# A change to a kernel

A Trainium2 kernel in raw Bass. Each change is traced through the code before it is run; then its result is given, and at the end why.

## The inputs

From the reference program:

~~~python
D_MODEL = 1024
BATCH = 1
SEQ = 512
DEPTH = 2
N_EVEN = (DEPTH + 1) // 2
N_ODD = DEPTH // 2
M_WIDTH = D_MODEL // 2
M_HEADS = 4
M_HEAD_DIM = M_WIDTH // M_HEADS
M_CONV = 4
QKV_BLOCK = 4
M_CHUNK = 64
S_WIDTH = D_MODEL // 2
S_GROUP = 16
S_GROUPS = S_WIDTH // S_GROUP
S_STATE = 64
DT_MIN = 1e-3
DT_MAX = 1e-1
IN_EVEN = 2 * M_WIDTH + S_WIDTH
MIX_EVEN = M_WIDTH + S_WIDTH
H_EXPAND = 128
H_HEADS = D_MODEL // H_EXPAND
H_WIDTH = H_HEADS * H_EXPAND
H_CHUNK = 64
IN_ODD = 4 * H_WIDTH
D_FF = -(-8 * D_MODEL // (3 * 256)) * 256
EPS = 1e-6
GRID_W = 64
CHUNK = 128
Q_BLOCK = 128
N_HEADS = 8
N_KV_HEADS = 2
HEAD_DIM = 64
GQA_GROUP = N_HEADS // N_KV_HEADS
ATTN_WIDTH = N_HEADS * HEAD_DIM
KV_WIDTH = N_KV_HEADS * HEAD_DIM
SG_HEADS = 8
SG_HEAD_DIM = 64
SG_WIDTH = SG_HEADS * SG_HEAD_DIM
MIX_WIDTH = ATTN_WIDTH + SG_WIDTH
IN_WIDTH = ATTN_WIDTH + 2 * KV_WIDTH + 2 * SG_WIDTH
D_FF_2 = 2816
CONV_W = 3
ROPE_THETA = 10000.0
_drawn_inputs = setup_inputs
def setup_inputs(seed=0):
    out = dict(first_inputs(seed))
    for name, value in second_inputs(seed + 1).items():
        if name != "x":
            out[name + "_2"] = value
    return out
def setup_inputs(seed=0):
    import zlib
    import numpy as np
    out = dict(_drawn_inputs(seed))
    spreads = {}
    factors = {'ab_conv_b': 3.871,
     'ab_a_re': 8.0,
     'ab_b_glu': 8.0,
     'c_lb_raw': 7.497,
     'q_norm_g_2': 7.096,
     'k_norm_g_2': 7.112,
     'sg_norm_g_2': 6.507,
     'sg_b_2': 3.343,
     'conv_b_2': 5.971}
    for name, (base, spread) in spreads.items():
        noise = np.random.default_rng([zlib.crc32(name.encode()), seed]).standard_normal(out[name].shape)
        drawn = base * np.exp(spread * noise) if base else spread * noise
        out[name] = __import__('jax').numpy.asarray(drawn.astype(out[name].dtype))
    for name, factor in factors.items():
        out[name] = (out[name] * factor).astype(out[name].dtype)
    return out
~~~

## The kernel

This version passes the check below. Parts that the changes do not touch are left out, as marked.

~~~python
from contextlib import ExitStack, contextmanager
import numpy as np
import concourse.bass as bass
from concourse import mybir
F32 = mybir.dt.float32
F32R = mybir.dt.float32r
ALU = mybir.AluOpType
ACT = mybir.ActivationFunctionType
AX = mybir.AxisListType
P = 128
SEQ = 512
D = 1024
KD = D // P
TT = SEQ // P
# ... lines 15 to 20 stand in the diff
SLAB_K = 8
DOWN = [8, 8, KF - 16]
M_HEADS = 4
# ... lines 24 to 28 left out
HEAD = 64
# ... lines 30 to 38 left out
    at = 0
# ... lines 40 to 49 left out
def constants():
# ... lines 51 to 61 left out
    swap = (k[:, None] == (k[None, :] + HEAD) % P).astype(np.float32)
# ... lines 63 to 70 left out
    cos = np.cos(ang).astype(np.float32)
    sin = (np.sin(ang) * np.where(upper, 1, -1)[:, None]).astype(np.float32)
    partner = np.where(upper, k - 16, k + 16)
    turn = (k[:, None] == partner[None, :]).astype(np.float32)
# ... lines 75 to 77 left out
class Count:
    def __init__(self):
        self.seen, self.shift = {}, {}
    def __call__(self, sem, by=1):
# ... lines 82 to 85 left out
        return value if sem.name not in self.shift else self.shift[sem.name] + value
    @contextmanager
    def loop(self, eng, times, per):
        before = dict(self.seen)
# ... lines 90 to 92 left out
        self.shift = {}
        turn = {k: v - before.get(k, 0) for k, v in self.seen.items() if v != before.get(k, 0)}
# ... lines 95 to 98 left out
def program(nc, a, upto):
    ctx = ExitStack()
    with ctx:
# ... lines 102 to 109 left out
        def sem(name):
            return ctx.enter_context(nc.semaphore(name))
        w_raw = place("w_raw", [P, RING, SLAB_K, P])
        w_hi = place("w_hi", [P, RING, SLAB_K, P], F32R)
# ... lines 114 to 116 left out
        h_hi = place("h_hi", [P, KD, SEQ], F32R)
        h_lo = place("h_lo", [P, KD, SEQ], F32R)
# ... lines 119 to 124 left out
        shifted, ident, ones = lead[:, 0:2 * P], lead[:, P:2 * P], lead[:, 2 * P:3 * P]
# ... lines 126 to 131 left out
        swap = early[:, 1312:1440]
        sign = early[:, 1440:1441]
        eps = place("eps", [P, 1])
# ... lines 135 to 138 left out
        tmp = place("tmp", [P, 4, SEQ])
        small = place("small", [P, 256])
# ... lines 141 to 144 left out
        def m(name, shape, kb, dt=F32):
            assert M0 + 1024 * kb + 4 * int(np.prod(shape[1:])) <= M1, name
            return place(name, shape, dt, at=M0 + int(1024 * kb))
# ... lines 148 to 212 left out
        c_i = m("c_i", [P, SEQ], 84)
        c_o = m("c_o", [P, SEQ], 86)
        late = m("late", [P, 2 * SEQ + 2 * P], 0)
# ... lines 216 to 236 stand in the diff
        bank_free = [sem(f"bank{b}_free") for b in range(8)]
        raw_full = [sem(f"raw{s}_full") for s in range(RING)]
        hi_done = sem("hi_done")
        lo_done = sem("lo_done")
        slab_done = sem("slab_done")
        lead_in, x_in, early_in, rows_in = sem("lead_in"), sem("x_in"), sem("early_in"), sem("rows_in")
        s5_in_sem, lstm_in = sem("s5_in"), sem("lstm_in")
        x_turned, x_ready = sem("x_turned"), sem("x_ready")
        par_turned, par_ready = sem("par_turned"), sem("par_ready")
        eps_ready = sem("eps_ready")
        sq_ready, sum_ready, stat_ready, std_ready = (sem(k) for k in ("sq_ready", "sum_ready", "stat_ready", "std_ready"))
        inv_ready, scale_ready, pool_step = sem("inv_ready"), sem("scale_ready"), sem("pool_step")
        h_ready, hid_ready, evac_ready = sem("h_ready"), sem("hid_ready"), sem("evac_ready")
        act_for_dve, dve_for_act = sem("ffn_scalar_to_vector"), sem("ffn_vector_to_scalar")
        vector_step = sem("vector_step")
        scalar_step = sem("scalar_step")
# ... lines 253 to 259 stand in the diff
        def cols(w):
            return w.rearrange("(k p) n -> p k n", p=P)
        SIZE = {"ab_in": 12, "ab_glu": 4, "ab_out": 8, "ffn1": 44, "ffn2": 24, "c_in": 32, "c_out": 8,
# ... lines 263 to 269 left out
        def col(name, i=0):
            c = ROWS[name] + i
            return par[:, c:c + 1]
# ... lines 273 to 276 left out
        def _(sp):
# ... lines 278 to 294 left out
            def plain(w, tiles):
                w = cols(w)
                def turn(i):
# ... lines 298 to 300 left out
            def pairs(w, v, at):
                w, v = cols(w), cols(v)
                def turn(i):
# ... lines 304 to 307 left out
            def deep(w):
                w = cols(w)
                def turn(i):
# ... lines 311 to 324 left out
                plain(a["c_w_out"][0], 8)
            def ffn(i):
                pairs(a["ffn_w1"][i], a["ffn_w3"][i], 0)
# ... lines 328 to 334 stand in the diff
                pairs(a["w_up_2"][i], a["w_up_2"][i], D_FF)
                deep(a["w_down_2"][i])
            for part in [ab, lambda: ffn(0), c, lambda: ffn(1), lambda: gated(0), lambda: conv_ffn(0),
# ... lines 338 to 345 left out
        def _(pool):
# ... lines 347 to 356 left out
            def twice(src, first):
                r, b = first % P, first // P
                for h in range(2):
                    pool.dma_start(rows[r:r + src.shape[0], b, HEAD * h:HEAD * h + HEAD], src).then_inc(rows_in, 16)
# ... lines 361 to 421 left out
            for i in range(2):
# ... lines 423 to 429 left out
                for h in range(8):
                    pool.dma_start(sgb[HEAD * (h % 2):HEAD * (h % 2) + HEAD, h // 2],
                                   a["sg_b_2"][i, h].partition_broadcast(HEAD)).then_inc(late_in, 16)
# ... lines 433 to 438 left out
        def _(pe):
            n = Count()
            at = {"slab": 0, "bank": 0}
            def take(b):
                pe.wait_ge(bank_free[b], n(bank_free[b]))
                return bank[b]
            def product(hi, lo, slabs, tiles, last=None):
                for _ in range(tiles):
                    out = take(at["bank"] % RING)
                    kt = 0
                    for many in slabs:
                        s = at["slab"] % RING
                        pe.wait_ge(lo_done, n(lo_done))
                        for k in range(many):
                            if last and kt == sum(slabs) - 1:
                                pe.wait_ge(*last)
                            for w, v in ((w_hi, hi), (w_lo, hi), (w_hi, lo)):
                                mm = nc.tensor.matmul(out[:], w[:, s, k], v[:, kt],
                                                      start=(kt == 0 and w is w_hi and v is hi),
                                                      stop=(kt == sum(slabs) - 1 and v is lo))
                            kt += 1
                        mm.then_inc(slab_done, 1)
                        at["slab"] += 1
                    at["bank"] += 1
            def products(hi, lo, slabs, tiles, last=None):
                times = tiles // RING
                per = [(lo_done, RING * len(slabs))] + [(bank_free[b], 1) for b in range(RING)]
                if times == 1:
                    product(hi, lo, slabs, RING, last)
                    return
                with n.loop(pe, times, per):
# ... lines 470 to 487 stand in the diff
            def from_h(tiles):
                group(h_hi, h_lo)
                product(h_hi, h_lo, [KD], -(GROUP - tiles) % RING)
                if tiles - GROUP >= RING:
                    products(h_hi, h_lo, [KD], (tiles - GROUP) // RING * RING)
            def sums(squares, tiles):
                out = take(4)
                if tiles == KD:
                    pe.wait_ge(sum_ready, n(sum_ready))
                    n(sq_ready, KD - 1)
                    terms = [sq_sum[:], squares[:, KD - 1]]
                else:
                    terms = [squares[:, k] for k in range(tiles)]
                pe.wait_ge(sq_ready, n(sq_ready, 1 if tiles == KD else tiles))
                for t in range(TT):
                    for k, term in enumerate(terms):
                        mm = nc.tensor.matmul(out[:, t:t + 1], term[:, t * P:(t + 1) * P], ones[:, 0:1], start=(k == 0),
                                              stop=(k == len(terms) - 1))
                mm.then_inc(stat_ready, 1)
                out = take(5)
                pe.wait_ge(inv_ready, n(inv_ready))
                for t in range(TT):
                    mm = nc.tensor.matmul(out[:, t * P:(t + 1) * P], inv[:, t:t + 1].to_broadcast([P, P]), ident,
                                          start=True, stop=True)
                mm.then_inc(scale_ready, 1)
# ... lines 513 to 520 left out
            for b in range(ROW_BLOCKS):
                out = take(4 + b % 4)
                r = block_rows(b)
                nc.tensor.transpose(out[:, 0:r], rows[0:r, b], ident[0:r, 0:r]).then_inc(par_turned, 1)
# ... lines 525 to 620 left out
                    nc.tensor.matmul(out[:], ones, lstm_t[:, 2], start=True, stop=True).then_inc(lstm["pe_to_vector"], 1)
                    out = take(3)
                    pe.wait_ge(lstm["scalar_to_pe"], n(lstm["scalar_to_pe"]))
                    nc.tensor.matmul(out[:], ones, lstm_t[:, 0], start=True, stop=True).then_inc(lstm["pe_to_scalar"], 1)
# ... lines 625 to 643 left out
            def c():
# ... lines 645 to 647 left out
                with n.loop(pe, C_HEADS, per):
# ... lines 649 to 654 left out
                    pe.wait_ge(hgrn["vector_to_pe"], n(hgrn["vector_to_pe"]))
# ... lines 656 to 662 left out
                    mm.then_inc(hgrn["pe_to_vector"], 1)
# ... lines 664 to 669 left out
                    mm.then_inc(hgrn["pe_to_vector"], 1)
                    out = take(2)
                    pe.wait_ge(hgrn["vector_to_pe"], n(hgrn["vector_to_pe"], 2))
# ... lines 673 to 681 left out
                    nc.tensor.matmul(out[:], ones, c_o[:], start=True, stop=True).then_inc(hgrn["pe_to_scalar"], 1)
                pe.wait_ge(h_ready, n(h_ready, C_HEADS))
                products(h_hi, h_lo, [8], 8)
# ... lines 685 to 757 stand in the diff
                down()
            for part in [ab, lambda: ffn(0), c, lambda: ffn(1), lambda: gated(0), lambda: conv_ffn(0),
                         lambda: gated(1), lambda: conv_ffn(1)][:upto]:
                part()
            pe.wait_ge(x_ready, KD * (1 + upto))
            for t in range(TT):
                for v in range(2):
                    out = take(4 + (2 * t + v) % 4)
                    for k in range(4):
                        mm = nc.tensor.transpose(out[:, k * P:(k + 1) * P], x[:, 4 * v + k, t * P:(t + 1) * P], ident)
                    mm.then_inc(out_turned, 1)
        @block.scalar
        def _(act):
            n = Count()
            at = {"split": 0, "bank": 0}
            def split():
                if at["split"] < N_SLABS:
                    s = at["split"] % RING
                    act.wait_ge(raw_full[s], n(raw_full[s], 16))
                    nc.scalar.activation(w_hi[:, s], w_raw[:, s], ACT.Copy).then_inc(hi_done, 1)
# ... lines 778 to 796 left out
            def squares(src, dst, wait=None):
                for k in range(src.shape[1]):
                    if wait is not None:
                        act.wait_ge(wait, n(wait))
                    nc.scalar.activation(dst[:, k], src[:, k], ACT.Square).then_inc(sq_ready, 1)
# ... lines 802 to 925 left out
            def c():
                e = small[:, 0:16]
                act.wait_ge(hgrn["vector_to_scalar"], n(hgrn["vector_to_scalar"]))
                nc.scalar.activation(e, e, ACT.Exp).then_inc(hgrn["scalar_to_vector"], 1)
# ... lines 930 to 941 left out
                with n.loop(act, C_HEADS, [(hgrn["vector_to_scalar"], 2), (hgrn["pe_to_scalar"], 4)]) as h:
                    nc.scalar.activation(c_i[:].unsqueeze(1), ic[:, bass.ds(h, 1)], ACT.Copy).then_inc(hgrn["scalar_to_pe"], 1)
                    act.wait_ge(hgrn["vector_to_scalar"], n(hgrn["vector_to_scalar"]))
                    nc.scalar.activation(c_f[:], c_f[:], ACT.Ln).then_inc(hgrn["scalar_to_vector"], 1)
                    act.wait_ge(hgrn["vector_to_scalar"], n(hgrn["vector_to_scalar"]))
                    nc.scalar.activation(c_e[:], c_b[:], ACT.Exp)
                    nc.scalar.activation(tmp[:, 0], c_d[:], ACT.Exp)
                    nc.scalar.activation(tmp[:, 1], c_d[:], ACT.Exp, scale=-1.0).then_inc(hgrn["scalar_to_vector"], 1)
                    act.wait_ge(hgrn["pe_to_scalar"], n(hgrn["pe_to_scalar"]))
                    nc.scalar.activation(c_it[:].rearrange("p t w -> p (t w)"), bank[4][:], ACT.Copy).then_inc(bank_free[4], 1)
                    act.wait_ge(hgrn["pe_to_scalar"], n(hgrn["pe_to_scalar"]))
                    nc.scalar.activation(c_kt[:].rearrange("p t w -> p (t w)"), bank[5][:], ACT.Copy).then_inc(bank_free[5], 1)
                    act.drain().then_inc(hgrn["scalar_to_pe"], 1)
                    act.wait_ge(hgrn["pe_to_scalar"], n(hgrn["pe_to_scalar"]))
                    nc.scalar.activation(c_o[:], bank[2][:], ACT.Square).then_inc(hgrn["scalar_to_pe"], 1)
                    act.wait_ge(hgrn["pe_to_scalar"], n(hgrn["pe_to_scalar"]))
                    nc.scalar.activation(tmp[:, 2], bank[3][:], ACT.Sqrt, bias=eps[:, 0:1], scale=1.0 / P)\
                        .then_inc(hgrn["scalar_to_vector"], 1)
                leave(y_mix, sq_mix, 1)
            def gated(i):
# ... lines 962 to 1016 stand in the diff
                load_root()
                def body(i):
                    for t in range(RING):
# ... lines 1020 to 1022 left out
                        if sq is not None:
                            act.wait_ge(x_ready, n(x_ready))
                        split()
                        if sq is not None:
                            k = bass.ds(i * RING + t, 1)
                            nc.scalar.activation(sq[:, k], x[:, k], ACT.Square).then_inc(sq_ready, 1)
                turns(2, RING * slabs, body, [(x_ready, RING)] if sq is not None else [])
                at["bank"] += KD
            def conv_ffn(i):
# ... lines 1032 to 1034 left out
                def body(j):
                    for p in range(2):
                        for v in range(2):
                            slab()
                            k = j * 2 + (p + v * KF + base)
                            nc.scalar.activation(tmp[:, 2 * p + v], bank[(first + 2 * p + v) % RING][:], ACT.Identity,
                                                 scale=col_at("up_conv", k + 2 * KF), bias=col_at("up_conv", k + 6 * KF))\
# ... lines 1042 to 1056 left out
        def _(dve):
# ... lines 1058 to 1076 left out
            def step(ins):
                ins.then_inc(vector_step, 1)
                n(vector_step)
            def settle(s=vector_step):
                dve.wait_ge(s, n.now(s))
            def own(ins, s):
                ins.then_inc(s, 1)
                n(s)
            def flag(s):
                dve.drain().then_inc(s, 1)
            def tt(out, x0, x1, op):
                step(nc.vector.tensor_tensor(out, x0, x1, op))
# ... lines 1089 to 1107 left out
            def normal_h(src, gain, k0=0):
                inverse()
                for k in range(0, src.shape[1], 2):
                    ts_ = [tmp[:, (k + j) % 4] for j in range(2)]
                    for j in range(2):
                        stt(ts_[j], src[:, k + j], col(gain[0], gain[1] + k + j), bank[5][:], ALU.mult, ALU.mult)
                    settle()
                    parts_of_h(ts_, k0 + k)
                flag(bank_free[5])
# ... lines 1117 to 1127 left out
            def only_split(slabs):
                for _ in range(slabs):
                    split()
                    n(slab_done)
# ... lines 1132 to 1136 left out
            def s5_prepare():
# ... lines 1138 to 1167 left out
                nc.vector.tensor_scalar(v[5], v[5], PI_IN, -PI_IN, ALU.min, ALU.max).then_inc(prep["vector_to_scalar"], 1)
# ... lines 1169 to 1209 left out
                for m_ in (1, 2, 4):
# ... lines 1211 to 1214 left out
                    a_, b_ = slice(1, m_ + 1), slice(m_ + 1, 2 * m_ + 1)
# ... lines 1216 to 1233 left out
                nc.vector.tensor_tensor(s5_q[:], s5_q[:], s5_big[:], ALU.add).then_inc(prep["vector_to_pe"], 1)
# ... lines 1235 to 1240 left out
                nc.vector.tensor_tensor(s5_out[:], s5_out[:], s5_big[:], ALU.subtract).then_inc(prep["vector_to_scalar"], 1)
# ... lines 1242 to 1433 left out
            def c():
# ... lines 1435 to 1466 left out
                with n.loop(dve, C_HEADS, per) as h:
# ... lines 1468 to 1476 left out
                    nc.vector.tensor_tensor(c_d[:].rearrange("p (c t) -> p c t", c=chunk), b3,
                                            b3[:, :, C_CHUNK - 1:C_CHUNK].to_broadcast([P, chunk, C_CHUNK]), ALU.subtract)\
                        .then_inc(hgrn["vector_to_scalar"], 1)
# ... lines 1480 to 1486 left out
                    dve.wait_ge(hgrn["pe_to_vector"], n(hgrn["pe_to_vector"]))
# ... lines 1488 to 1491 left out
                    dve.wait_ge(hgrn["pe_to_vector"], n(hgrn["pe_to_vector"]))
# ... lines 1493 to 1509 left out
                    ts(h_hi[:, k], tmp[:, 0:1], 1.0, None, ALU.mult, None)
                    settle()
                    own(nc.vector.tensor_tensor(h_lo[:, k], tmp[:, 0:1], h_hi[:, k].bitcast(F32), ALU.subtract), h_ready)
                    settle(h_ready)
                leave(1)
# ... lines 1515 to 1589 stand in the diff
                def body(i):
                    for t in range(RING):
                        only_split(slabs - 1)
# ... lines 1593 to 1595 left out
                        own(nc.vector.tensor_tensor(x[:, k], x[:, k], bank[b][:].unsqueeze(1), ALU.add), x_ready)
# ... lines 1597 to 1599 left out
                at["bank"] += KD
            def conv_ffn(i):
# ... lines 1602 to 1604 left out
                def body(j):
                    for p in range(2):
                        only_split(2)
                        for v in range(2):
# ... lines 1609 to 1614 left out
                            ins = nc.vector.scalar_tensor_tensor(c_[:, 0:SEQ - 1], bank[b][:, 1:SEQ],
# ... lines 1616 to 1682 left out
~~~

## The check

Each version is built for the chip and then run in the instruction-level simulator with its race detector on. The run must end, and the outputs must be finite and agree with the reference within bounds. A version can fail by a data race, a semaphore race, a deadlock, NaN or inf, wrong values, a read of memory that it has not written, or a refusal by the build. The simulator fills memory that was never written with NaN and refuses most reads of bytes that still belong to an earlier tile.

## Change 1, to the kernel above

~~~diff
--- before.py
+++ after.py
@@ -15,6 +15,9 @@
 D_FF = 2816
 KF = D_FF // P
 EPS = 1e-6
+UNITS = 8 * TT
+MIX_AT = (8, 12, 16, 20)
+IN_ORDER = [4, 5, 0, 1, 2, 3, 10, 11, 12, 13, 6, 7, 8, 9]
 RING = 4
 AHEAD = 4
 GROUP = 3
@@ -216,21 +219,29 @@
         cos, sin = late[:, 0:SEQ], late[:, SEQ:2 * SEQ]
         turn, halves = late[:, 2 * SEQ:2 * SEQ + P], late[:, 2 * SEQ + P:2 * SEQ + 2 * P]
         qa = m("qa", [P, 5, SEQ], 6)
-        k_swap = m("k_swap", [P, SEQ], 84)
         va = m("va", [P, SEQ], 16)
         ua = m("ua", [P, 4, SEQ], 18)
         vva = m("vva", [P, 4, SEQ], 26)
         v_tok = m("v_tok", [P, TT, P], 34)
         vv_tok = m("vv_tok", [P, TT, SEQ], 36)
         sgw = m("sgw", [P, 8, P], 44)
+        mixed = m("mixed", [P, SEQ], 44)
         sgw_t = m("sgw_t", [P, 8, P], 48)
         sgb = m("sgb", [P, 4, P], 52)
         sgn = m("sgn", [P, SEQ], 54)
-        prob = m("prob", [P, 2, SEQ], 56)
-        prob_t = m("prob_t", [P, TT, SEQ], 60)
-        oa = m("oa", [P, 4, SEQ], 68)
-        g_t = m("g_t", [P, 4, SEQ], 76)
-        g_small = small[:, 64:128]
+        k_pad = m("k_pad", [P, 4, SEQ], 56)
+        prob = tmp
+        prob_t = [m("prob_t0", [P, TT, SEQ], 64), m("prob_t1", [P, TT, SEQ], 26)]
+        qk_sq = m("qk_sq", [P, 5, SEQ], 72)
+        oa = m("oa", [P, 4, SEQ], 72)
+        oa_sq = m("oa_sq", [P, 4, SEQ], 80)
+        ua_sq = m("ua_sq", [P, 4, SEQ], 36)
+        head_dev = small[:, 64:64 + 40]
+        gate_dev = small[:, 104:104 + 32]
+        top_score = small[:, 136:140]
+        shift = small[:, 140:144]
+        total = small[:, 144:148]
+        share = small[:, 148:152]
         bank = [ctx.enter_context(nc.psum_tensor(f"bank{b}", [P, 512], F32)) for b in range(8)]
         us_dram = nc.dram_tensor("us_dram", [4 * P, STEP, CH], F32, kind="Internal").ap()
         ys_dram = nc.dram_tensor("ys_dram", [4 * P, STEP, CH], F32, kind="Internal").ap()
@@ -253,7 +264,15 @@
         def five(name):
             return {k: sem(f"{name}_{k}") for k in ("pe_to_vector", "pe_to_scalar", "vector_to_pe",
                                                      "scalar_to_pe", "vector_to_scalar", "scalar_to_vector")}
-        prep, s5, lstm, hgrn, att = five("prep"), five("s5"), five("lstm"), five("hgrn"), five("att")
+        prep, s5, lstm, hgrn = five("prep"), five("s5"), five("lstm"), five("hgrn")
+        qk_squared, qk_summed, qk_rooted, qk_inverted, qk_spread, qk_normal, qk_partner, k_turned, q_turned = (
+            sem(f"qk_{k}") for k in ("squared", "summed", "rooted", "inverted", "spread", "normal", "partner", "k", "q"))
+        k_swapped, v_in, v_turned, v_copied = (sem(k) for k in ("k_swapped", "v_in", "v_turned", "v_copied"))
+        vv_in, sgw_turned, sgw_copied, vv_turned, vv_copied, vv_summed, vv_rooted, vv_normal, gate_mixed, gated_ready = (
+            sem(k) for k in ("vv_in", "sgw_turned", "sgw_copied", "vv_turned", "vv_copied", "vv_summed", "vv_rooted",
+                             "vv_normal", "gate_mixed", "gated_ready"))
+        score_ready, max_ready, exp_ready, prob_ready, prob_turned, prob_copied, head_done = (
+            sem(k) for k in ("score_ready", "max_ready", "exp_ready", "prob_ready", "prob_turned", "prob_copied", "head_done"))
         us_stored, us_loaded, ys_stored, ys_loaded = (sem(k) for k in ("us_stored", "us_loaded", "ys_stored", "ys_loaded"))
         late_in, us_ready, ys_ready = sem("late_in"), sem("us_ready"), sem("ys_ready")
         out_turned, out_ready, out_stored = sem("out_turned"), sem("out_ready"), sem("out_stored")
@@ -328,7 +347,7 @@
                 deep(a["ffn_w2"][i])
             def gated(i):
                 w = cols(a["w_in_2"][i])
-                for t in range(14):
+                for t in IN_ORDER:
                     load(w[:, :, t * P:(t + 1) * P])
                 plain(a["w_o_2"][i], 8)
             def conv_ffn(i):
@@ -470,18 +489,18 @@
                     product(hi, lo, slabs, RING, last)
                 at["slab"] += (times - 1) * RING * len(slabs)
                 at["bank"] += (times - 1) * RING
-            def group(hi, lo):
+            def group(hi, lo, order=range(KD)):
                 outs = [take((at["bank"] + t) % RING) for t in range(GROUP)]
-                for k in range(KD):
+                for j, k in enumerate(order):
                     pe.wait_ge(h_ready, n(h_ready))
                     for t in range(GROUP):
                         s = (at["slab"] + t) % RING
-                        if k == 0:
+                        if j == 0:
                             pe.wait_ge(lo_done, n(lo_done))
                         for w, v in ((w_hi, hi), (w_lo, hi), (w_hi, lo)):
-                            mm = nc.tensor.matmul(outs[t][:], w[:, s, k], v[:, k], start=(k == 0 and w is w_hi and v is hi),
-                                                  stop=(k == KD - 1 and v is lo))
-                        if k == KD - 1:
+                            mm = nc.tensor.matmul(outs[t][:], w[:, s, k], v[:, k], start=(j == 0 and w is w_hi and v is hi),
+                                                  stop=(j == KD - 1 and v is lo))
+                        if j == KD - 1:
                             mm.then_inc(slab_done, 1)
                 at["slab"] += GROUP
                 at["bank"] += GROUP
@@ -685,73 +704,100 @@
                 sums(sq_mix, KD)
             def gated(i):
                 sums(sq_ffn if i else sq_in, KD)
-                from_h(14)
+                group(h_hi, h_lo)
+                product(h_hi, h_lo, [KD], 4)
+                out = take(4)
+                pe.wait_ge(qk_squared, n(qk_squared, 5))
                 pe.wait_ge(late_in, n(late_in, 16 * 11))
+                for t in range(TT):
+                    for j in range(5):
+                        c = 2 * (5 * t + j)
+                        mm = nc.tensor.matmul(out[:, c:c + 2], qk_sq[:, j, t * P:(t + 1) * P], halves[:, 0:P:HEAD],
+                                              start=True, stop=True)
+                mm.then_inc(qk_summed, 1)
+                product(h_hi, h_lo, [KD], 1)
+                pe.wait_ge(qk_inverted, n(qk_inverted))
+                for j in (4, 0, 1, 2, 3):
+                    out = take(4 + j % 4)
+                    for t in range(TT):
+                        for hh in range(2):
+                            c = 2 * (5 * t + j) + hh
+                            mm = nc.tensor.matmul(out[HEAD * hh:HEAD * hh + HEAD, t * P:(t + 1) * P],
+                                                  head_dev[:, c:c + 1].to_broadcast([P, HEAD]), ident, start=True, stop=True)
+                    mm.then_inc(qk_spread, 1)
+                product(h_hi, h_lo, [KD], 1)
+                for j in (4, 0, 1, 2, 3):
+                    out = take(4 + j % 4)
+                    pe.wait_ge(qk_normal, n(qk_normal))
+                    nc.tensor.matmul(out[:], turn, qa[:, j], start=True, stop=True).then_inc(qk_partner, 1)
+                product(h_hi, h_lo, [KD], 1)
+                out = take(4)
+                pe.wait_ge(k_turned, n(k_turned))
+                nc.tensor.matmul(out[:], swap, qa[:, 4], start=True, stop=True).then_inc(k_swapped, 1)
+                out = take(5)
+                pe.wait_ge(v_in, n(v_in))
+                for t in range(TT):
+                    mm = nc.tensor.transpose(out[:, t * P:(t + 1) * P], va[:, t * P:(t + 1) * P], ident)
+                mm.then_inc(v_turned, 1)
                 for v in range(2):
-                    out = take(4 + v)
+                    out = take(6 + v)
                     for h in range(4):
                         mm = nc.tensor.transpose(out[:, h * P:(h + 1) * P], sgw[:, 4 * v + h], ident)
-                    mm.then_inc(att["pe_to_scalar"], 1)
-                pe.wait_ge(att["scalar_to_pe"], n(att["scalar_to_pe"]))
-                out = take(6)
+                    mm.then_inc(sgw_turned, 1)
+                product(h_hi, h_lo, [KD], 1)
+                pe.wait_ge(vv_in, n(vv_in))
                 for t in range(TT):
-                    mm = nc.tensor.transpose(out[:, t * P:(t + 1) * P], va[:, t * P:(t + 1) * P], ident)
-                mm.then_inc(att["pe_to_scalar"], 1)
-                for t in range(TT):
-                    out = take((7, 4, 5, 6)[t])
+                    out = take(4 + t)
                     for f in range(4):
                         mm = nc.tensor.transpose(out[:, f * P:(f + 1) * P], vva[:, f, t * P:(t + 1) * P], ident)
-                    mm.then_inc(att["pe_to_scalar"], 1)
-                for t in range(5):
-                    out = take(4 + 2 * (t % 2))
-                    pe.wait_ge(att["scalar_to_pe"], n(att["scalar_to_pe"]))
-                    nc.tensor.matmul(out[:], halves, g_t[:, t % 2], start=True, stop=True).then_inc(att["pe_to_scalar"], 1)
-                    out = take(5 + 2 * (t % 2))
-                    pe.wait_ge(att["vector_to_pe"], n(att["vector_to_pe"]))
-                    nc.tensor.matmul(out[:], turn, qa[:, t], start=True, stop=True).then_inc(att["pe_to_vector"], 1)
-                pe.wait_ge(att["vector_to_pe"], n(att["vector_to_pe"]))
-                out = take(6)
-                nc.tensor.matmul(out[:], swap, qa[:, 4], start=True, stop=True).then_inc(att["pe_to_vector"], 1)
-                for j in range(4):
-                    out = take(j)
+                    mm.then_inc(vv_turned, 1)
+                product(h_hi, h_lo, [KD], 3)
+                def scores(u):
+                    h, t = u // TT, u % TT
+                    out = take(2 + u % 3)
+                    nc.tensor.matmul(out[:], qa[:, h // 2, t * P:(t + 1) * P], k_pad[:, 2 * (h // 4) + h % 2],
+                                     start=True, stop=True).then_inc(score_ready, 1)
+                def mix(j):
+                    out = take(5)
                     if j == 0:
-                        pe.wait_ge(att["vector_to_pe"], n(att["vector_to_pe"]))
+                        pe.wait_ge(vv_normal, n(vv_normal))
+                        pe.wait_ge(sgw_copied, n(sgw_copied))
                     for t in range(TT):
                         for hh in range(2):
                             mm = nc.tensor.matmul(out[HEAD * hh:HEAD * hh + HEAD, t * P:(t + 1) * P],
                                                   vv_tok[:, t, (2 * j + hh) * HEAD:(2 * j + hh + 1) * HEAD],
                                                   sgw_t[:, 2 * j + hh], start=True, stop=True)
-                    mm.then_inc(att["pe_to_vector"], 1)
-                def scores(u):
-                    h, t = u // TT, u % TT
-                    r = HEAD * (h % 2)
-                    keys = qa[r:r + HEAD, 4] if h // 4 == h % 2 else k_swap[r:r + HEAD]
-                    out = take(4 + u % 2)
-                    nc.tensor.matmul(out[:], qa[r:r + HEAD, h // 2, t * P:(t + 1) * P], keys, start=True, stop=True)\
-                        .then_inc(att["pe_to_vector"], 1)
+                    mm.then_inc(gate_mixed, 1)
+                def values(h):
+                    r, b = HEAD * (h % 2), (h // 2) % 2
+                    out = take(b) if h % 2 == 0 else bank[b]
+                    pe.wait_ge(prob_copied, n(prob_copied, TT))
+                    for s in range(TT):
+                        mm = nc.tensor.matmul(out[r:r + HEAD, :], v_tok[:, s, HEAD * (h // 4):HEAD * (h // 4) + HEAD],
+                                              prob_t[h % 2][:, s], start=(s == 0), stop=(s == TT - 1))
+                    mm.then_inc(head_done, 1)
+                pe.wait_ge(q_turned, n(q_turned))
+                pe.wait_ge(v_copied, n(v_copied))
                 scores(0)
-                for u in range(8 * TT):
-                    h, t = u // TT, u % TT
-                    if u + 1 < 8 * TT:
-                        scores(u + 1)
+                scores(1)
+                for u in range(UNITS):
+                    if u + 2 < UNITS:
+                        scores(u + 2)
                     out = take(6 + u % 2)
-                    pe.wait_ge(att["vector_to_pe"], n(att["vector_to_pe"]))
+                    pe.wait_ge(prob_ready, n(prob_ready))
                     for s in range(TT):
-                        mm = nc.tensor.transpose(out[:, s * P:(s + 1) * P], prob[:, u % 2, s * P:(s + 1) * P], ident)
-                    mm.then_inc(att["pe_to_scalar"], 1)
-                    if t == TT - 1:
-                        if h % 2 == 0:
-                            o = take(h // 2)
-                        r = HEAD * (h % 2)
-                        pe.wait_ge(att["scalar_to_pe"], n(att["scalar_to_pe"]))
-                        for s in range(TT):
-                            mm = nc.tensor.matmul(o[r:r + HEAD, :], v_tok[:, s, HEAD * (h // 4):HEAD * (h // 4) + HEAD],
-                                                  prob_t[:, s], start=(s == 0), stop=(s == TT - 1))
-                        mm.then_inc(att["pe_to_scalar"], 1)
-                for v in range(2):
-                    sums(g_t, 4)
-                pe.wait_ge(h_ready, n(h_ready, KD))
-                products(h_hi, h_lo, [8], 8)
+                        mm = nc.tensor.transpose(out[:, s * P:(s + 1) * P], prob[:, u % 4, s * P:(s + 1) * P], ident)
+                    mm.then_inc(prob_turned, 1)
+                    if u % TT == 1 and u > TT:
+                        values(u // TT - 1)
+                    if u in MIX_AT:
+                        mix(MIX_AT.index(u))
+                values(7)
+                sums(ua_sq, 4)
+                sums(oa_sq, 4)
+                group(h_hi, h_lo, (4, 5, 6, 7, 0, 1, 2, 3))
+                product(h_hi, h_lo, [KD], 1)
+                products(h_hi, h_lo, [KD], 4)
             def conv_ffn(i):
                 sums(sq_in, KD)
                 from_h(2 * KF)
@@ -962,55 +1008,64 @@
                 if i == 0:
                     squares(x, sq_in, x_ready)
                 deviation(D)
-                for t in range(14):
+                for t in IN_ORDER:
+                    if t == IN_ORDER[6]:
+                        act.wait_ge(qk_summed, n(qk_summed))
+                        nc.scalar.activation(head_dev, bank[4][:, 0:40], ACT.Sqrt, bias=eps[:, 0:1], scale=1.0 / HEAD)\
+                            .then_inc(qk_rooted, 1)
                     slab()
                     b = turned_bank()
-                    dst = qa[:, t] if t < 5 else va[:] if t == 5 else ua[:, t - 6] if t < 10 else vva[:, t - 10]
-                    nc.scalar.activation(dst, bank[b][:], ACT.Copy if t < 6 else ACT.Gelu_apprx_tanh).then_inc(bank_free[b], 1)
-                act.drain().then_inc(att["scalar_to_pe"], 1)
-                for v in range(2):
-                    act.wait_ge(att["pe_to_scalar"], n(att["pe_to_scalar"]))
-                    nc.scalar.activation(sgw_t[:, 4 * v:4 * v + 4].rearrange("p h w -> p (h w)"), bank[4 + v][:], ACT.Copy)\
-                        .then_inc(bank_free[4 + v], 1)
-                act.wait_ge(att["pe_to_scalar"], n(att["pe_to_scalar"]))
-                nc.scalar.activation(v_tok[:].rearrange("p t w -> p (t w)"), bank[6][:], ACT.Copy).then_inc(bank_free[6], 1)
-                for t in range(TT):
-                    b = (7, 4, 5, 6)[t]
-                    act.wait_ge(att["pe_to_scalar"], n(att["pe_to_scalar"]))
-                    nc.scalar.activation(vv_tok[:, t], bank[b][:], ACT.Copy).then_inc(bank_free[b], 1)
-                act.drain().then_inc(att["scalar_to_vector"], 1)
-                for t in range(5):
-                    nc.scalar.activation(g_t[:, t % 2], qa[:, t], ACT.Square).then_inc(att["scalar_to_pe"], 1)
-                    act.wait_ge(att["pe_to_scalar"], n(att["pe_to_scalar"]))
-                    nc.scalar.activation(g_t[:, 2 + t % 2], bank[4 + 2 * (t % 2)][:], ACT.Sqrt, bias=eps[:, 0:1], scale=1.0 / HEAD)\
-                        .then_inc(att["scalar_to_vector"], 1)
-                act.wait_ge(att["vector_to_scalar"], n(att["vector_to_scalar"]))
-                nc.scalar.activation(g_small[:, 0:32], g_small[:, 0:32], ACT.Sqrt, bias=eps[:, 0:1], scale=1.0 / HEAD)\
-                    .then_inc(att["scalar_to_vector"], 1)
+                    if t < 5:
+                        nc.scalar.activation(qk_sq[:, t], bank[b][:], ACT.Square).then_inc(qk_squared, 1)
+                        nc.scalar.activation(qa[:, t], bank[b][:], ACT.Copy).then_inc(bank_free[b], 1)
+                    elif t == 5:
+                        nc.scalar.activation(va[:], bank[b][:], ACT.Copy).then_inc(bank_free[b], 1)
+                        act.drain().then_inc(v_in, 1)
+                    else:
+                        dst = ua[:, t - 6] if t < 10 else vva[:, t - 10]
+                        nc.scalar.activation(dst, bank[b][:], ACT.Gelu_apprx_tanh).then_inc(bank_free[b], 1)
+                    if t == 13:
+                        act.drain().then_inc(vv_in, 1)
+                        act.wait_ge(v_turned, n(v_turned))
+                        nc.scalar.activation(v_tok[:].rearrange("p t w -> p (t w)"), bank[5][:], ACT.Copy).then_inc(bank_free[5], 1)
+                        act.drain().then_inc(v_copied, 1)
+                        for v in range(2):
+                            act.wait_ge(sgw_turned, n(sgw_turned))
+                            nc.scalar.activation(sgw_t[:, 4 * v:4 * v + 4].rearrange("p h w -> p (h w)"), bank[6 + v][:],
+                                                 ACT.Copy).then_inc(bank_free[6 + v], 1)
+                        act.drain().then_inc(sgw_copied, 1)
+                    if t == 6:
+                        for v in range(TT):
+                            act.wait_ge(vv_turned, n(vv_turned))
+                            nc.scalar.activation(vv_tok[:, v], bank[4 + v][:], ACT.Copy).then_inc(bank_free[4 + v], 1)
+                        act.drain().then_inc(vv_copied, 1)
+                act.wait_ge(vv_summed, n(vv_summed))
+                nc.scalar.activation(gate_dev, gate_dev, ACT.Sqrt, bias=eps[:, 0:1], scale=1.0 / HEAD).then_inc(vv_rooted, 1)
                 def exps(u):
-                    act.wait_ge(att["vector_to_scalar"], n(att["vector_to_scalar"]))
-                    nc.scalar.activation(prob[:, u % 2], bank[4 + u % 2][:], ACT.Exp, bias=g_small[:, 34 + u % 2:35 + u % 2],
-                                         scale=HEAD ** -0.5, accum_out=g_small[:, 36 + u % 2:37 + u % 2])\
-                        .then_inc(att["scalar_to_vector"], 1)
+                    act.wait_ge(max_ready, n(max_ready))
+                    nc.scalar.activation(prob[:, u % 4], bank[2 + u % 3][:], ACT.Exp, bias=shift[:, u % 4:u % 4 + 1],
+                                         scale=HEAD ** -0.5, accum_out=total[:, u % 4:u % 4 + 1]).then_inc(exp_ready, 1)
+                def head_out(j):
+                    act.wait_ge(head_done, n(head_done, 2))
+                    nc.scalar.activation(oa_sq[:, j], bank[j % 2][:], ACT.Square).then_inc(sq_ready, 1)
+                    nc.scalar.activation(oa[:, j], bank[j % 2][:], ACT.Copy).then_inc(bank_free[j % 2], 1)
                 exps(0)
-                for u in range(8 * TT):
+                for u in range(UNITS):
+                    if u + 1 < UNITS:
+                        exps(u + 1)
                     h, t = u // TT, u % TT
-                    if u + 1 < 8 * TT:
-                        exps(u + 1)
-                    act.wait_ge(att["pe_to_scalar"], n(att["pe_to_scalar"]))
-                    nc.scalar.activation(prob_t[:, :, t * P:(t + 1) * P], bank[6 + u % 2][:].rearrange("p (s w) -> p s w", s=TT),
+                    act.wait_ge(prob_turned, n(prob_turned))
+                    nc.scalar.activation(prob_t[h % 2][:, :, t * P:(t + 1) * P], bank[6 + u % 2][:].rearrange("p (s w) -> p s w", s=TT),
                                          ACT.Copy).then_inc(bank_free[6 + u % 2], 1)
-                    if t == TT - 1:
-                        act.drain().then_inc(att["scalar_to_pe"], 1)
-                        act.wait_ge(att["pe_to_scalar"], n(att["pe_to_scalar"]))
-                        if h % 2:
-                            nc.scalar.activation(oa[:, h // 2], bank[h // 2][:], ACT.Copy).then_inc(bank_free[h // 2], 1)
-                act.drain().then_inc(scalar_step, 1)
-                act.wait_ge(scalar_step, n(scalar_step))
-                squares(oa, g_t)
+                    act.drain().then_inc(prob_copied, 1)
+                    if t == 2 and h % 2 == 0 and h:
+                        head_out(h // 2 - 1)
+                    if u - 4 in MIX_AT:
+                        j = MIX_AT.index(u - 4)
+                        act.wait_ge(gated_ready, n(gated_ready))
+                        nc.scalar.activation(ua_sq[:, j], ua[:, j], ACT.Square).then_inc(sq_ready, 1)
                 deviation(4 * P)
-                act.wait_ge(att["vector_to_scalar"], n(att["vector_to_scalar"]))
-                squares(ua, g_t)
+                head_out(3)
                 deviation(4 * P)
                 stay(1, sq_in)
             def stay(slabs, sq):
@@ -1515,75 +1570,93 @@
                 add_normal(y_mix, 40)
             def gated(i):
                 normal_h(x, ("attn_norm", 8 * i))
-                only_split(14)
-                at["bank"] += 14
+                for v, half in enumerate((slice(HEAD, P), slice(0, HEAD), slice(HEAD, P), slice(0, HEAD))):
+                    step(nc.vector.memset(k_pad[half, v], 0.0))
+                only_split(6)
+                dve.wait_ge(qk_rooted, n(qk_rooted))
+                own(nc.vector.reciprocal(head_dev, head_dev), qk_inverted)
+                flag(bank_free[4])
+                only_split(1)
                 dve.wait_ge(late_in, 16 * 11 * (i + 1))
-                dve.wait_ge(att["scalar_to_vector"], n(att["scalar_to_vector"]))
-                for t in range(5):
-                    dve.wait_ge(att["scalar_to_vector"], n(att["scalar_to_vector"]))
-                    flag(bank_free[4 + 2 * (t % 2)])
-                    step(nc.vector.reciprocal(tmp[:, 0], g_t[:, 2 + t % 2]))
-                    settle()
-                    nc.vector.scalar_tensor_tensor(qa[:, t], qa[:, t], col("q_norm" if t < 4 else "k_norm", i), tmp[:, 0],
-                                                   ALU.mult, ALU.mult).then_inc(att["vector_to_pe"], 1)
-                    dve.wait_ge(att["pe_to_vector"], n(att["pe_to_vector"]))
-                    tt(tmp[:, 1], bank[5 + 2 * (t % 2)][:], sin, ALU.mult)
-                    tt(qa[:, t], qa[:, t], cos, ALU.mult)
-                    settle()
-                    flag(bank_free[5 + 2 * (t % 2)])
-                    tt(qa[:, t], qa[:, t], tmp[:, 1], ALU.add)
-                settle()
-                flag(att["vector_to_pe"])
-                dve.wait_ge(att["pe_to_vector"], n(att["pe_to_vector"]))
-                step(nc.vector.tensor_copy(k_swap[:], bank[6][:]))
-                settle()
-                flag(bank_free[6])
+                for j in (4, 0, 1, 2, 3):
+                    dve.wait_ge(qk_spread, n(qk_spread))
+                    own(nc.vector.scalar_tensor_tensor(qa[:, j], qa[:, j], col("q_norm" if j < 4 else "k_norm", i),
+                                                       bank[4 + j % 4][:], ALU.mult, ALU.mult), qk_normal)
+                    flag(bank_free[4 + j % 4])
+                only_split(1)
+                settle(qk_normal)
+                for place_, j in enumerate((4, 0, 1, 2, 3)):
+                    a_, b = tmp[:, place_ % 4], 4 + j % 4
+                    dve.wait_ge(qk_partner, n(qk_partner))
+                    tt(a_, bank[b][:], sin, ALU.mult)
+                    tt(qa[:, j], qa[:, j], cos, ALU.mult)
+                    settle()
+                    flag(bank_free[b])
+                    if j == 4:
+                        own(nc.vector.tensor_tensor(qa[:, j], qa[:, j], a_, ALU.add), k_turned)
+                    else:
+                        tt(qa[:, j], qa[:, j], a_, ALU.add)
+                    if j == 0:
+                        settle(k_turned)
+                        step(nc.vector.tensor_copy(k_pad[0:HEAD, 0], qa[0:HEAD, 4]))
+                        step(nc.vector.tensor_copy(k_pad[HEAD:P, 3], qa[HEAD:P, 4]))
+                        only_split(1)
+                    if j == 2:
+                        only_split(1)
+                dve.wait_ge(k_swapped, n(k_swapped))
+                step(nc.vector.tensor_copy(k_pad[0:HEAD, 2], bank[4][0:HEAD]))
+                step(nc.vector.tensor_copy(k_pad[HEAD:P, 1], bank[4][HEAD:P]))
+                flag(bank_free[4])
+                flag(q_turned)
+                only_split(2)
+                dve.wait_ge(vv_copied, n(vv_copied))
                 for t in range(TT):
                     tt(tmp[:, t], vv_tok[:, t], vv_tok[:, t], ALU.mult)
                 settle()
                 for t in range(TT):
-                    step(nc.vector.tensor_reduce(g_small[:, 8 * t:8 * t + 8], tmp[:, t].rearrange("p (h d) -> p h d", h=8),
+                    step(nc.vector.tensor_reduce(gate_dev[:, 8 * t:8 * t + 8], tmp[:, t].rearrange("p (h d) -> p h d", h=8),
                                                  AX.X, ALU.add))
-                settle()
-                flag(att["vector_to_scalar"])
-                dve.wait_ge(att["scalar_to_vector"], n(att["scalar_to_vector"]))
-                step(nc.vector.reciprocal(g_small[:, 0:32], g_small[:, 0:32]))
+                flag(vv_summed)
+                only_split(2)
+                dve.wait_ge(vv_rooted, n(vv_rooted))
+                settle()
+                step(nc.vector.reciprocal(gate_dev, gate_dev))
                 settle()
                 for t in range(TT):
                     tt(vv_tok[:, t].rearrange("p (h d) -> p h d", h=8), vv_tok[:, t].rearrange("p (h d) -> p h d", h=8),
-                       g_small[:, 8 * t:8 * t + 8].unsqueeze(2).to_broadcast([P, 8, HEAD]), ALU.mult)
+                       gate_dev[:, 8 * t:8 * t + 8].unsqueeze(2).to_broadcast([P, 8, HEAD]), ALU.mult)
                 settle()
                 for t in range(TT):
                     tt(vv_tok[:, t], vv_tok[:, t], sgn[:], ALU.mult)
-                settle()
-                flag(att["vector_to_pe"])
-                for j in range(4):
-                    dve.wait_ge(att["pe_to_vector"], n(att["pe_to_vector"]))
-                    tt(tmp[:, j].rearrange("p (c w) -> p c w", c=TT), bank[j][:].rearrange("p (c w) -> p c w", c=TT),
-                       sgb[:, j].unsqueeze(1).to_broadcast([P, TT, P]), ALU.add)
-                    settle()
-                    flag(bank_free[j])
-                    tt(ua[:, j], ua[:, j], tmp[:, j], ALU.mult)
-                settle()
+                flag(vv_normal)
                 def maxima(u):
-                    dve.wait_ge(att["pe_to_vector"], n(att["pe_to_vector"]))
-                    step(nc.vector.tensor_reduce(g_small[:, 32 + u % 2:33 + u % 2], bank[4 + u % 2][:], AX.X, ALU.max))
-                    settle()
-                    nc.vector.tensor_scalar(g_small[:, 34 + u % 2:35 + u % 2], g_small[:, 32 + u % 2:33 + u % 2], -HEAD ** -0.5,
-                                            None, ALU.mult).then_inc(att["vector_to_scalar"], 1)
+                    c = u % 4
+                    dve.wait_ge(score_ready, n(score_ready))
+                    step(nc.vector.tensor_reduce(top_score[:, c:c + 1], bank[2 + u % 3][:], AX.X, ALU.max))
+                    settle()
+                    own(nc.vector.tensor_scalar(shift[:, c:c + 1], top_score[:, c:c + 1], -HEAD ** -0.5, None, ALU.mult), max_ready)
                 maxima(0)
-                for u in range(8 * TT):
-                    if u + 1 < 8 * TT:
-                        maxima(u + 1)
-                    dve.wait_ge(att["scalar_to_vector"], n(att["scalar_to_vector"]))
-                    flag(bank_free[4 + u % 2])
-                    step(nc.vector.reciprocal(g_small[:, 38 + u % 2:39 + u % 2], g_small[:, 36 + u % 2:37 + u % 2]))
-                    settle()
-                    nc.vector.tensor_scalar(prob[:, u % 2], prob[:, u % 2], g_small[:, 38 + u % 2:39 + u % 2], None, ALU.mult)\
-                        .then_inc(att["vector_to_pe"], 1)
+                maxima(1)
+                for u in range(UNITS):
+                    if u + 2 < UNITS:
+                        maxima(u + 2)
+                    c = u % 4
+                    dve.wait_ge(exp_ready, n(exp_ready))
+                    step(nc.vector.reciprocal(share[:, c:c + 1], total[:, c:c + 1]))
+                    flag(bank_free[2 + u % 3])
+                    settle()
+                    own(nc.vector.tensor_scalar(prob[:, c], prob[:, c], share[:, c:c + 1], None, ALU.mult), prob_ready)
+                    if u - 1 in MIX_AT:
+                        j = MIX_AT.index(u - 1)
+                        dve.wait_ge(gate_mixed, n(gate_mixed))
+                        tt(mixed[:].rearrange("p (c w) -> p c w", c=TT), bank[5][:].rearrange("p (c w) -> p c w", c=TT),
+                           sgb[:, j].unsqueeze(1).to_broadcast([P, TT, P]), ALU.add)
+                        settle()
+                        flag(bank_free[5])
+                        own(nc.vector.tensor_tensor(ua[:, j], ua[:, j], mixed[:], ALU.mult), gated_ready)
+                settle(prob_ready)
+                normal_h(ua, ("sg_gain", 4 * i), 4)
                 normal_h(oa, ("attn_gain", 4 * i), 0)
-                flag(att["vector_to_scalar"])
-                normal_h(ua, ("sg_gain", 4 * i), 4)
                 add_result(1)
             def add_result(slabs):
                 first = at["bank"]
~~~

### Trace

1. The diff in order.
 - Constants `UNITS`=32, `MIX_AT`, `IN_ORDER`.
 - SBUF placements: `mixed`, `k_pad`, two `prob_t`, `qk_sq`, `oa`, `oa_sq`, `ua_sq`; `prob = tmp`; new slices of `small`.
 - `att` is replaced by named semaphores.
 - The sync queue loads the input slabs in `IN_ORDER`.
 - `group` takes an `order`.
 - PE `gated`: products interleaved with the q/k norm, rotation and transposes; `scores` on banks 2-4, `mix` on 5, transposes on 6-7, `values` on 0-1.
 - ACT `gated`: q/k squares, `vv_tok`, `exps`, `head_out`, `ua_sq`.
 - DVE `gated`: `k_pad`, norms, maxima, gating; `only_split(14)` is divided and `at["bank"] += 14` is removed.

2. Placements in KiB of the m region. `vv_tok` [P,4,512] is 36-44; `ua_sq` is 36-44, the same bytes. `vva` is 26-34, as is `prob_t[1]`. `sgw` is 44-48 and `mixed` 44-46. `k_pad` is 56-64, `prob_t[0]` 64-72. `qk_sq` is 72-82, `oa` 72-80, `oa_sq` 80-88. The old layout reached 88 too (`c_o` at 86), so the limit is not moved. In `small`, `head_dev` is 64-103, `gate_dev` 104-135, and four groups of four run to 151, under 256. Each aliased pair needs its last read placed before the first new write.

3. Slab counts. PE: 3+4+1+1+1+1+3 = 14. DVE `only_split`: 6+1+1+1+1+2+2 = 14. `IN_ORDER` names each of 0..13 once. The PE group takes slabs 4, 5, 0, then product(4) takes 1, 2, 3, 10. All five q/k tiles therefore precede the sums, which wait for five `qk_squared`. ACT squares them in that order.

4. Does ACT stall at its `qk_summed` wait? `IN_ORDER[6]` is 10. ACT waits there before freeing the bank of slab 10, while PE issues the sums after the product of slab 10. That product needs its bank free from three slabs earlier, which ACT has already released. `qk_summed` arrives, ACT roots bank 4, and DVE inverts it and frees bank 4. No cycle appears in this part.

5. Are `k_pad` zeros and copies disjoint and ordered? Memsets cover upper half of 0, lower of 1, upper of 2, lower of 3. Copies fill lower 0, upper 3, lower 2, upper 1. Every byte is written, and `flag(q_turned)` drains DVE before PE proceeds. A K=128 product with one half zero gives the K=64 score. For h=0 the index is 0, for h=1 it is 1, for h=4 it is 2, for h=7 it is 3; each matches the head parity and the k head. Closed.

6. `prob` reuse. `exps(4)` writes `prob[:,0]`, issued in ACT's trip u=3 after trip 2 waited for `prob_turned` 3. PE had by then finished unit 0's transposes, and the Trainium skill's TensorE page says matmuls complete in program order. The reuse holds.

7. `prob_t` reuse. `values(0)` is issued at PE u=5 and reads `prob_t[0]`. ACT rewrites `prob_t[0]` at u=8 after `prob_turned` 9, later in PE order than `values(0)`. `values(1)` at u=9 precedes the rewrite at u=12. `vva` was last read by the `vv_turned` transposes, which ACT waited for before `vv_tok`. Both aliases hold.

8. `ua_sq` against `vv_tok`. ACT has `if u - 4 in MIX_AT`, so trips 12, 16, 20, 24 write `ua_sq[:, j]` for j = 0..3. At u=12 this writes KiB 36-38, which is `vv_tok[:, 0]`, all 512 columns. Who still reads it? `mix(j)` runs at PE trips 8, 12, 16, 20, and for every t in 0..3 it reads `vv_tok[:, t, (2 * j + hh) * HEAD:...]`. The outer index is the token tile, not j. So `mix(1)`, `mix(2)` and `mix(3)` all read `vv_tok[:, 0]`, at columns 128-255, 256-383 and 384-511.

9. Does anything hold ACT's u=12 square until `mix(1)` ends? ACT waits for `prob_turned` 13, then `gated_ready` 1. PE increments `prob_turned` to 13 on unit 12's transposes, and issues `mix(1)` after them in the same trip. `gated_ready` 1 comes from DVE trip 9 and stands for `mix(0)` only. `exps(13)` needs `max_ready` 14, which depends on `scores(13)`, issued by PE in trip 11. None stands for `mix(1)`.

10. Does anything hold `mix(1)` back until ACT's write? Its waits are bank 5 free, given by DVE in trip 9, and the earlier `vv_normal` and `sgw_copied`. The last ACT result before it is `exps(12)` through `prob_ready` 13, earlier than the square. The PE read of `vv_tok[:, 0, 128:256]` and the ACT write of the same bytes are unordered on every schedule.

11. `mix(2)` at u=16 is worse in value: `prob_ready` 17 follows `exps(16)`, which ACT issues in trip 15 after the u=12 square. `mix(2)` therefore reads squares of `ua` in place of normalised tokens. It comes later than the unordered pair.

12. The removed `at["bank"] += 14` on DVE. `only_split` as printed does not alter `at["bank"]`, and `add_result` starts from `first = at["bank"]`. PE has advanced by 14, which is 2 mod 4, so its output projection starts two banks away from the DVE count. The line choosing `b` is left out, but the printed start no longer agrees with PE. This points to a second fault, met only at the end of `gated`.

13. The late loads of the next layer against `mixed` depend on Pool waits that are left out; no verdict rests on them.

14. Weighing: the earliest certain fault is in the first `gated`, unit 12, where ACT's square into `ua_sq[:, 0]` and PE's `mix(1)` read of `vv_tok[:, 0]` share bytes with no wait between them. The read by `mix(2)` and the shifted bank count come afterwards. The forecast is that the race detector stops on this SBUF pair.

Verdict before the run: it fails with a data race (chance of passing: 3 in 100).

### Result

The version failed with a data race.

~~~text
RaceCondition: Single-core race (core 0)
WRITE(ua_sq_152) without proper synchronization with prior op READ(vv_tok_140) which is PE instruction #5867, but this WRITE is only synchronized with PE instructions through #5866.
Prior Instruction I-4560 :  PE Matmult wait:S[bank5_free]>=41 out=[dt.float32@bank5_set:[[512, 64], [1, 128]]] in=[dt.float32@sgw_t_143_set+256:[[1024, 128], [1, 128]], dt.float32@vv_tok_140_set+128:[[2048, 128], [1, 64]]] start_tensor_calc=True stop_tensor_calc=True tile_size=(128, 64) tile_position=(0, 0) 
Current Instruction I-8647 : ACT Activation wait:S[gated_ready]>=1 out=[dt.float32@ua_sq_152_set:[[2048, 128], [1, 512]]] in=[dt.float32@ua_137_set:[[2048, 128], [1, 512]], 0, 1, 0] func=ActivationFunctionType.Square  update:S[sq_ready]++1
Prior Instruction Traceback:
  File
~~~

## Trying a fix

Steps 8 to 10 found this: ACT's WRITE of ua_sq_152 waits only for gated_ready>=1, leaving PE #5867, a READ of vv_tok_140 at +128 in mix(1), uncovered. The squares must follow mix(3). Step 12's lost DVE advance of 14 banks needs restoring too.

~~~diff
--- before.py
+++ after.py
@@ -1061,8 +1061,7 @@
                     if t == 2 and h % 2 == 0 and h:
                         head_out(h // 2 - 1)
-                    if u - 4 in MIX_AT:
-                        j = MIX_AT.index(u - 4)
-                        act.wait_ge(gated_ready, n(gated_ready))
-                        nc.scalar.activation(ua_sq[:, j], ua[:, j], ACT.Square).then_inc(sq_ready, 1)
+                    if u == MIX_AT[-1] + 4:
+                        act.wait_ge(gated_ready, n(gated_ready, len(MIX_AT)))
+                        squares(ua, ua_sq)
                 deviation(4 * P)
                 head_out(3)
@@ -1658,4 +1657,5 @@
                 normal_h(ua, ("sg_gain", 4 * i), 4)
                 normal_h(oa, ("attn_gain", 4 * i), 0)
+                at["bank"] += 14
                 add_result(1)
             def add_result(slabs):
~~~

The fourth gated_ready follows DVE's wait for the fourth gate_mixed, so every PE read of vv_tok precedes all four squares. They stay four in number and precede the drain that values(7) counts, so sums(ua_sq, 4) finds them written. DVE again starts its result banks where PE does. The bank correction rests on printed counts; left-out Pool waits and the rest of the new schedule, never run past this point, are the main risk. Chance of passing: 80 in 100.

The patched version passed the check.

The pass bears out that placing the four squares behind the fourth `gated_ready` is enough while the buffers overlap; the overlap of `ua_sq` and `vv_tok` stays in place, now ordered, in the simulator (the patched version was not run on a chip). This cures the fault. Given up is the spread of the squares over trips 12, 16 and 20. The bank line was not tested alone, and its effect rests partly on the left-out choice of `b`.

## Why change 1 failed

The deciding rule comes from the code: bytes that two buffers share may be overwritten through the newer one only when that write is ordered after the last access to those bytes through the older one. Before the change, `vv_tok` shared no bytes with the squares, which went to `g_t` at 76 KiB.

A chip would be exposed to the same hazard (not run): the Trainium skill's overview calls unsynchronised access to the same memory a real hazard.

The second rule is that PE and DVE must advance their own bank counts by the same amount, modulo `RING`.

The trace in hindsight. Steps 8 to 10 decided it. Step 4 is false in "three slabs earlier": with `at["bank"] % RING` and RING 4, the bank was last used four slabs earlier, by tile 0; its conclusion stands. Step 12's second fault rests partly on the left-out choice of `b`. The patched version adds 14 before `add_result`, and its pass agrees with step 12, but the missing line's effect alone was not run. Step 11's read of squares by `mix(2)` follows from the code but was not run. Step 13 left its doubt to hidden lines; the patched version keeps `mixed`, and its pass settles that doubt for the simulator.

To carry over. When a new buffer is placed over an older one and written slice by slice, list which slices each later reader touches. A counter that marks one reader done does not free a slice that the next readers also use.
